# A change to a kernel

A Trainium2 kernel in raw Bass. Each change is traced through the code before it is run; then its result is given, and at the end why.

## The inputs

From the reference program:

~~~python
D_MODEL = 1024
BATCH = 1
SEQ = 256
DEPTH = 1
MOBA_HEADS = 8
MOBA_HEAD_DIM = 64
MOBA_WIDTH = MOBA_HEADS * MOBA_HEAD_DIM
MOBA_BLOCK = 256
MOBA_TOPK = 3
MOBA_QCHUNK = 16
HGRN_HEADS = 4
HGRN_EXPAND = 128
HGRN_HEAD_DIM = 128
HGRN_WIDTH = HGRN_HEADS * HGRN_EXPAND
HGRN_CHUNK = 64
IN_SIZES = (MOBA_WIDTH, MOBA_WIDTH, MOBA_WIDTH,
            HGRN_WIDTH, HGRN_WIDTH, HGRN_WIDTH, HGRN_WIDTH,
            D_MODEL, D_MODEL)
IN_COLS = sum(IN_SIZES)
PEER_HEADS = 8
PEER_NKEYS = 128
PEER_EXPERTS = PEER_NKEYS * PEER_NKEYS
PEER_KEY_DIM = 128
PEER_HALF = PEER_KEY_DIM // 2
PEER_TOPK = 16
PEER_TOKEN_CHUNK = 512
DEEPNORM_ALPHA = (2.0 * DEPTH) ** 0.25
DEEPNORM_BETA = (8.0 * DEPTH) ** -0.25
LN_EPS = 1e-5
RMS_EPS = 1e-6
kernel_name = "hybrid_moba_hgrn2_peer_deepnorm_adaln"
F32 = jnp.float32
_drawn_inputs = setup_inputs
def setup_inputs(seed: int = 0) -> dict:
    key = jax.random.key(seed)
    ks = jax.random.split(key, 20)
    D, L = D_MODEL, DEPTH
    n = jax.random.normal
    return {
        'x': n(ks[0], (BATCH, SEQ, D), F32),
        'c': n(ks[1], (BATCH, D), F32),
        'w_ada': n(ks[2], (L, D, 6 * D), F32) * (0.5 * D ** -0.5),
        'b_ada': n(ks[3], (L, 6 * D), F32) * 0.01,
        'w_in': n(ks[4], (L, D, IN_COLS), F32) * D ** -0.5,
        'w_branch_a': n(ks[5], (L, MOBA_WIDTH, D), F32) * (MOBA_WIDTH ** -0.5 * DEEPNORM_BETA),
        'w_branch_b': n(ks[6], (L, HGRN_WIDTH, D), F32) * (HGRN_WIDTH ** -0.5 * DEEPNORM_BETA),
        'w_out': n(ks[7], (L, D, D), F32) * (D ** -0.5 * DEEPNORM_BETA),
        'hgrn_lb': 1.0 + 0.1 * n(ks[8], (L + 1, HGRN_WIDTH), F32),
        'hgrn_norm_g': 1.0 + 0.01 * n(ks[9], (L, HGRN_WIDTH), F32),
        'ln1_g': 1.0 + 0.01 * n(ks[10], (L, D), F32),
        'ln1_b': 0.01 * n(ks[11], (L, D), F32),
        'peer_wq': n(ks[12], (L, D, PEER_HEADS * PEER_KEY_DIM), F32) * D ** -0.5,
        'peer_subkeys': n(ks[13], (L, PEER_HEADS, 2, PEER_NKEYS, PEER_HALF), F32) * PEER_HALF ** -0.5,
        'peer_u': n(ks[14], (L, PEER_EXPERTS, D), F32) * D ** -0.5,
        'peer_v': n(ks[15], (L, PEER_EXPERTS, D), F32) * DEEPNORM_BETA,
        'ln2_g': 1.0 + 0.01 * n(ks[16], (L, D), F32),
        'ln2_b': 0.01 * n(ks[17], (L, D), F32),
    }
def setup_inputs(seed=0):
    import zlib
    import numpy as np
    out = dict(_drawn_inputs(seed))
    spreads = {}
    factors = {'b_ada': 5.304,
     'hgrn_lb': 23.841,
     'hgrn_norm_g': 200.0,
     'ln1_g': 66.909,
     'ln1_b': 66.349,
     'ln2_g': 194.414,
     'ln2_b': 188.271,
     'w_branch_a': 2.78}
    for name, (base, spread) in spreads.items():
        noise = np.random.default_rng([zlib.crc32(name.encode()), seed]).standard_normal(out[name].shape)
        drawn = base * np.exp(spread * noise) if base else spread * noise
        out[name] = __import__('jax').numpy.asarray(drawn.astype(out[name].dtype))
    for name, factor in factors.items():
        out[name] = (out[name] * factor).astype(out[name].dtype)
    return out
~~~

## The kernel

This version passes the check below. Parts that the changes do not touch are left out, as marked.

~~~python
from contextlib import ExitStack
import concourse.bass as bass
from concourse import mybir
P = 128
F32 = mybir.dt.float32
F32R = mybir.dt.float32r
U32 = mybir.dt.uint32
I32 = mybir.dt.int32
ALU = mybir.AluOpType
ACT = mybir.ActivationFunctionType
AX = mybir.AxisListType.X
T = 256
TT = T // P
D = 1024
# ... lines 15 to 18 left out
CH = 64
NCH = T // CH
NK = 128
PH = 8
TOPK = 16
ALPHA = 2.0 ** 0.25
LN_EPS = 1e-5
RMS_EPS = 1e-6
NEG = -3.0e38
FAR = 1.0e30
HF, HQ, HI, QA, KA, VA, HGATE, GA, GB = 0, 2, 4, 6, 8, 10, 12, 14, 18
BRANCH, WOUT, WQ, NA = 22, 26, 30, 34
NATURAL = set(range(HI, HI + 2)) | set(range(HGATE, HGATE + 2)) | set(range(VA, VA + 2)) | set(range(WOUT, WQ))
DVE_EVAC = set(range(HQ, HQ + 2)) | set(range(HGATE, HGATE + 2)) | set(range(BRANCH, WQ))
NG = NK // 2
RING = 4
FIRST = 8
FW = 256 * FIRST
UP = 2 * (NA - FIRST)
VP = UP + NK
QUAD = 4
SCORES_AFTER = (0, 8, 14)
NS = 16
TD = T - NS
T1 = TD - P
QUADS = P // NS
POOL_PIECES = 22
EXP_AFTER = (8, 16, 28, 37)
NORMAL_AT = 77
INDEX_AFTER = 39
OH = T1 // 4
OH_AT = [85 + 10 * n // 7 for n in range(OH)]
GATED_AT = [OH_AT[1] - 1] + [p + 1 for p in OH_AT[1:-2:2]]
GA_U = OH_AT[0] // 2
DOT_AT = [4 + 5 * c // 2 for c in range(NS)]
GELU_AT = DOT_AT[-1] + 1
ADD_AT = [GELU_AT + 8 + 3 * c for c in range(NS)]
SPLIT_AT = 101
X1_AT = 106
# ... lines 58 to 63 stand in the diff
ADA_TILES = 3 * KC
CHUNK_SLOTS = 3
X_AT = 20
GT2_ROW, GT2_LOAD, GT2_SUM, GT2_ADD = 62, 70, 72, 112
G_ROWS = 4
ADDED = 2 * (WQ - FIRST) + 1
def lo_count(m):
    return m + 1 if m < ADDED else m
def used(b, h=1):
    return 2 * (b - FIRST) + h + 1
def evac_count(b):
    mine = b in DVE_EVAC
    return sum(1 for x in range(b + 1) if (x in DVE_EVAC) == mine)
ADA_PER_BLOCK = {9: 2, 10: 1, 11: 1, 12: 1, 13: 1, 14: 2, 15: 2, 16: 2, 17: 2, 18: 2, 20: 3, 21: 1, 22: 1, 23: 1, 27: 1, 28: 1}
assert sum(ADA_PER_BLOCK.values()) == ADA_TILES
def ada_at(b):
    first = sum(n for x, n in ADA_PER_BLOCK.items() if x < b)
    return list(range(first, first + ADA_PER_BLOCK.get(b, 0)))
def layer(nc, xT_d, x_d, c_d, ada1_d, ada3_d, w_ada_d, b_cols_d, b_ada_d, w1_d, ws_d, lb_d, norm_g_d, ln1_g_d, ln1_b_d, ln1_cols_d,
          keys_d, u_d, v_d, u_rows_d, ln2_g_d, ln2_b_d, x1_d, gates_d, out_d):
    with ExitStack() as ctx:
        base = nc.sbuf_base + (-nc.sbuf_base) % 64
        def sb(name, at, shape, dt=F32):
            return nc.alloc_sbuf_tensor_at(name, [P] + list(shape), dt, offset=base + 4 * at)
        def sem(name):
            return ctx.enter_context(nc.semaphore(name))
        raw = sb("raw", 0, [RING, 1024])
        w_hi = sb("w_hi", 4096, [RING, 1024], F32R)
        w_lo = sb("w_lo", 8192, [RING, 1024], F32R)
        a_hi = sb("a_hi", 12288, [KC, T], F32R)
        a_lo = sb("a_lo", 14336, [KC, T], F32R)
        SM, AR = 16384, 17344
        small_at = [SM]
        def small(name, n, dt=F32):
            at = small_at[0]
            small_at[0] += -(-n // 8) * 8
            assert small_at[0] <= AR
            return sb(name, at, [n], dt)
        ident = small("ident", P)
        iota = small("iota", P)
# ... lines 104 to 129 left out
        mv = small("mv", TT * 2)
        std = small("std", TT)
        rstd = small("rstd", TT)
# ... lines 133 to 226 left out
        ln2_g = sb("ln2_g", E0 + 3072, [D])
        ln2_b = sb("ln2_b", E0 + 4096, [D])
        z2 = sb("z2", E0 + 5120, [TT, D])
# ... lines 230 to 245 left out
        px_two = ctx.enter_context(nc.psum_tensor("px23", [P, 1024], F32))
        px = [bank("px0"), bank("px1"), px_two[:, 0:512], px_two[:, 512:1024]]
        p1 = [pw[0], pw[1], pv[0], pv[1], px[1], px[2], px[0], px[3]]
        def x1_columns(t, k):
            bank = pv[0] if t == 1 and k in (2, 3) else px[2 * t + k // 4]
# ... lines 251 to 279 left out
        pool_chain, dve_chain, act_chain = sem("pool_chain"), sem("dve_chain"), sem("act_chain")
# ... lines 281 to 305 left out
        out_done = sem("out_done")
# ... lines 307 to 321 left out
        var2_ready, std2_ready, rstd_ready, shift_ready, zn_ready, z2_scaled = (sem(s) for s in (
            "var2_ready", "std2_ready", "rstd_ready", "shift_ready", "zn_ready", "z2_scaled"))
# ... lines 324 to 333 left out
        def _(sp):
# ... lines 335 to 397 left out
                q = slice(n * G_ROWS * P, (n + 1) * G_ROWS * P)
                sp.dma_start(g_row[:, (n % 2) * G_ROWS:(n % 2 + 1) * G_ROWS].rearrange("p r t -> p (r t)"),
                             gates_d.rearrange("(i f) o -> i (f o)", i=P)[:, q]).then_inc(g_landed[n % 2], 16)
            table = gates_d.rearrange("(n i f) o -> n i (f o)", i=P, n=ZERO_DMAS)
            sp.wait_ge(zero_ready, 1)
            for m in range(UP, VP + NK):
                load_piece(m)
                n = POOL_ZEROS + (m - UP) // 2
                if (m - UP) % 2 and n < ZERO_DMAS:
                    sp.dma_start(table[n].rearrange("i (a f) -> i a f", f=ZERO),
                                 zero[:, :].unsqueeze(1).broadcast_to([P, NK * P // ZERO // ZERO_DMAS, ZERO])) \
                        .then_inc(gt1_bias_zero_landed, 16)
                if m == VP + 1:
                    sp.wait_ge(scattered, 16 * PH * TOPK)
                    sp.wait_ge(oh_used, OH)
                    for n in range(2):
                        load_gates(n)
                k = m - UP - 2 * INDEX_AFTER - 8
                if k == 0:
                    sp.wait_ge(sp_named, 1)
                    sp.wait_ge(gate_ready, 2 * TT)
                if 0 <= k < 2 * QUADS and k % 2 == 0:
                    q = slice(k // 2 * NS, (k // 2 + 1) * NS)
                    sp.dma_start(sp_idx[q, :], sp_place[T1:P, q]).then_inc(sp_landed, 16)
                if 0 <= k < 2 * QUADS and k % 2 == 1:
                    q = slice(k // 2 * NS, (k // 2 + 1) * NS)
                    sp.dma_start(sp_gate[q, :], gate[1][T1:P, :, :].rearrange("p h k -> p (h k)")[:, q]).then_inc(sp_landed, 16)
                r = m - VP
                if r >= 2 * G_ROWS and r % G_ROWS == 0:
                    load_gates(r // G_ROWS)
                if GT2_LOAD <= r < GT2_LOAD + 4 * KC and (r - GT2_LOAD) % 4 == 0:
                    k = (r - GT2_LOAD) // 4
                    if k == 0:
                        sp.wait_ge(piece_used, VP + GT2_ROW)
                    if k >= 2:
                        sp.wait_ge(gt2_summed, k - 1)
                    sp.dma_start(ada2[k % 2][:, :], w_ada_d[k * P:(k + 1) * P, 3 * D:4 * D]).then_inc(ada2_landed[k % 2], 16)
            for half in range(2):
                q = slice(half * 512, (half + 1) * 512)
# ... lines 437 to 445 stand in the diff
            n = [0]
            def link(ins):
                n[0] += 1
                ins.then_inc(pool_chain, 1)
                pool.wait_ge(pool_chain, n[0])
            def split_lo(m):
                pool.wait_ge(hi_ready, m + 1)
                nc.gpsimd.tensor_tensor(w_lo[:, m % RING], raw[:, m % RING], w_hi[:, m % RING].bitcast(F32), ALU.subtract) \
                    .then_inc(lo_ready, 1)
            nc.gpsimd.memset(zero[:, :], 0.0).then_inc(zero_ready, 1)
            nc.gpsimd.memset(ones_pp[:, :], 1.0)
            nc.gpsimd.memset(ones_col[:, :], 1.0).then_inc(consts, 1)
            link(nc.gpsimd.memset(ident[:, :], 0.0))
            nc.gpsimd.affine_select(out=ident[:, :], in_=ident[:, :], compare_op=ALU.not_equal, fill=1.0,
                                    base=0, pattern=[[-1, P]], channel_multiplier=1).then_inc(consts, 1)
            link(nc.gpsimd.iota(dist[:, 0:P].bitcast(I32), pattern=[[-1, P]], base=0, channel_multiplier=1))
            link(nc.gpsimd.iota(dist[:, P:3 * P].bitcast(I32), pattern=[[-1, 2 * P]], base=P, channel_multiplier=1))
            link(nc.gpsimd.tensor_copy(dist[:, :], dist[:, :].bitcast(I32)))
            link(nc.gpsimd.affine_select(out=dist[:, 0:P], in_=dist[:, 0:P], compare_op=ALU.is_ge, fill=FAR,
                                         base=0, pattern=[[-1, P]], channel_multiplier=1))
            nc.gpsimd.affine_select(out=dist[:, P:3 * P], in_=dist[:, P:3 * P], compare_op=ALU.is_ge, fill=FAR,
                                    base=P, pattern=[[-1, 2 * P]], channel_multiplier=1).then_inc(consts, 1)
            link(nc.gpsimd.iota(token[:, :].bitcast(I32), pattern=[[0, 1]], base=0, channel_multiplier=1))
            nc.gpsimd.tensor_copy(token[:, :], token[:, :].bitcast(I32))
            link(nc.gpsimd.iota(iota[:, :].bitcast(I32), pattern=[[1, P]], base=0, channel_multiplier=0))
            nc.gpsimd.tensor_copy(iota[:, :], iota[:, :].bitcast(I32)).then_inc(consts, 1)
            pool.wait_ge(mod1_ready, KC)
            link(nc.gpsimd.memset(scan_m[:, :], 1.0))
            nc.gpsimd.memset(scan_m[:, :].rearrange("p (n c) -> p n c", c=CH)[:, :, 0:1], 0.0).then_inc(consts, 1)
            nc.gpsimd.memset(aT[:, :, :, :], 0.0).then_inc(consts, 1)
            table = gates_d.rearrange("(n i f) o -> n i (f o)", i=P, n=ZERO_DMAS)
            def clear(first, last):
                for n in range(first, last):
                    pool.wait_ge(lo_ready, 4 + 46 * n // ZERO_DMAS)
                    pool.dma_start(table[n].rearrange("i (a f) -> i a f", f=ZERO),
                                   zero[:, :].unsqueeze(1).broadcast_to([P, NK * P // ZERO // ZERO_DMAS, ZERO])) \
                        .then_inc(zero_landed, 16)
            pool.wait_ge(zero_ready, 1)
            clear(0, 5)
# ... lines 485 to 499 left out
            pool.wait_ge(gt1_bias_zero_landed, 16 * (1 + ZERO_DMAS - POOL_ZEROS))
            for h in range(PH):
                if h % 4 == 0:
                    pool.wait_ge(gate_ready, h // 4 + 1)
                if h:
                    pool.wait_ge(scattered, 16 * TOPK * h)
                for k in range(TOPK):
                    nc.gpsimd.indirect_dma_start(gates_d, bass.IndirectOffsetOnAxis(ap=place[:, h, k:k + 1], axis=0),
                                                 gate[0][:, h, k:k + 1], None, compute_op=ALU.add).then_inc(scattered, 16)
            def fetch(table, x):
                nc.gpsimd.indirect_dma_start(sp_row[x % 2][:, :], None, table, bass.IndirectOffsetOnAxis(
                    ap=sp_idx[:, x % NS:x % NS + 1], axis=0)).then_inc(sp_row_landed[x % 2], 16)
            pool.wait_ge(scattered, 16 * TOPK * PH)
            pool.wait_ge(sp_landed, 32 * QUADS)
            pool.wait_ge(idxT_done, 2)
            pool.wait_ge(oh_used, OH)
            for c in range(NS):
                if c >= 2:
                    pool.wait_ge(sp_summed, c - 1)
                fetch(u_rows_d, c)
            pool.wait_ge(piece_used, VP + E_ROWS)
            pool.wait_ge(x1_spilled, 16)
            pool.dma_start(x1_b[:, :, :], x1_d.rearrange("(a p) n -> p a n", p=P)).then_inc(x1_back, 16)
            pool.dma_start(ln1_g[:, :], ln1_g_d.partition_broadcast(P)).then_inc(x1_back, 16)
            pool.dma_start(ln1_b[:, :], ln1_b_d.partition_broadcast(P)).then_inc(x1_back, 16)
            pool.dma_start(gt2_b[:, :], b_ada_d[0:1, 5 * D:6 * D].rearrange("a n -> (a n)").partition_broadcast(P)) \
                .then_inc(gt2_bias_landed, 16)
            pool.dma_start(ln2_g[:, :], ln2_g_d.partition_broadcast(P)).then_inc(end_landed, 16)
            pool.dma_start(ln2_b[:, :], ln2_b_d.partition_broadcast(P)).then_inc(end_landed, 16)
            pool.wait_ge(sp_summed, NS)
            v_rows = v_d.rearrange("j i d -> (j i) d")
            for c in range(NS):
                if c >= 2:
                    pool.wait_ge(sp_added, c)
                fetch(v_rows, NS + c)
            pool.wait_ge(end_landed, 32)
            for half in range(2):
                q = slice(half * 512, (half + 1) * 512)
                pool.wait_ge(zn_ready, half + 1)
                nc.gpsimd.tensor_tensor(z2[:, 0, q], z2[:, 0, q], ln2_g[:, q], ALU.mult).then_inc(z2_scaled, 1)
# ... lines 540 to 546 stand in the diff
                return nc.scalar.activation(out, in_, ACT.Copy, **kw)
            def split_hi(m):
                act.wait_ge(raw_landed[m % RING], 16 * (m // RING + 1))
                if m >= RING:
                    act.wait_ge(piece_used, m - RING + 1)
                if m == ADDED:
                    copy(w_lo[:, m % RING], raw[:, m % RING], scale=-1.0).then_inc(neg_ready, 1)
                copy(w_hi[:, m % RING], raw[:, m % RING]).then_inc(hi_ready, 1)
            def take_query(r):
                act.wait_ge(piece_used, used(WQ + r))
                copy(qpT[:, 2 * r:2 * r + 2], pw[r % 2][:, :].rearrange("p (c t) -> p c t", c=2)).then_inc(act_took, 1)
            act.dma_start(lb_raw[:, :], lb_d).then_inc(lb_landed, 16)
            act.dma_start(b_cols[:, :], b_cols_d).then_inc(small_landed, 16)
            act.wait_ge(c_landed, 16)
            nc.scalar.activation(c_sig[:, :], c_col[:, :], ACT.Sigmoid).then_inc(c_sig_ready, 1)
            act.wait_ge(lb_max_ready, 1)
            nc.scalar.activation(lb_e[:, :], lb_e[:, :], ACT.Exp).then_inc(lb_e_ready, 1)
            def split_hi1(c, h):
                q = slice(h * FW // 2, (h + 1) * FW // 2)
                if c == 0 and h:
                    act.wait_ge(raw1_head_landed, 16)
                else:
                    act.wait_ge(raw1_landed[c % CHUNK_SLOTS], 16 * (c // CHUNK_SLOTS + 1))
                if c >= 2:
                    act.wait_ge(chunk_used, c - 1)
                copy(hi1[c % 2][:, q], raw1[c % CHUNK_SLOTS][:, q]).then_inc(hi1_ready, 1)
            for half in range(2):
                act.wait_ge(sc_row_done, half + 1)
                copy(sc_row[:, half * 512:(half + 1) * 512], (pw[0], px[0])[half][:, :]).then_inc(sc_row_ready, 1)
            for c in range(KC):
                split_hi1(c, 0)
                act.wait_ge(x_chunk_landed[c], 16)
                act.wait_ge(mod1_ready, c + 1)
                for out in (a_hi, xT):
                    last = nc.scalar.activation(out[:, c], xT[:, c], ACT.Identity, scale=mod1[:, 2 * c + 1:2 * c + 2],
                                                bias=mod1[:, 2 * c:2 * c + 1])
                last.then_inc(h_hi_ready, 1)
                split_hi1(c, 1)
            def split_block(b):
                split_hi(2 * (b - FIRST))
# ... lines 587 to 589 left out
            for e in range(FIRST):
# ... lines 591 to 597 left out
                elif e < QA:
                    copy(vh[:, r], src[:, :]).then_inc(act_took, 1)
                else:
                    copy(qT[:, 2 * r:2 * r + 2], src[:, :].rearrange("p (c t) -> p c t", c=2), scale=DH ** -0.5).then_inc(act_took, 1)
            for b in range(FIRST + 2, NA):
# ... lines 603 to 608 left out
                if VA <= e < VA + 2:
                    r = e - VA
                    copy(va[:, :, r * 256:(r + 1) * 256], pw[s][:, :].rearrange("p (a n) -> p a n", a=TT)).then_inc(act_took, 1)
# ... lines 612 to 615 left out
                if KA <= e < KA + 2:
                    r = e - KA
                    copy(kT[:, 2 * r:2 * r + 2], pw[s][:, :].rearrange("p (c t) -> p c t", c=2)).then_inc(act_took, 1)
                if GA <= e < GA + 4:
                    r = e - GA
                    copy(sig_a[:, 2 * r:2 * r + 2], pw[s][:, :].rearrange("p (c t) -> p c t", c=2)).then_inc(act_took, 1)
# ... lines 622 to 628 left out
                if b == FIRST + 3:
                    act.wait_ge(d_ready, 2)
                    nc.scalar.activation(k_e[:, :], q_e[:, :], ACT.Exp, scale=-1.0).then_inc(act_chain, 1)
# ... lines 632 to 637 left out
                if b == 14:
                    for t, src in enumerate((pv[1], pv[0])):
# ... lines 640 to 642 left out
                        for c in range(2):
                            q = slice(c * CH, (c + 1) * CH)
                            last = copy(aT[q, t, :, c * CH:(c + 1) * CH],
                                        src[q, :].rearrange("p (h t) -> p h t", h=HG)[:, :, c * CH:(c + 1) * CH])
                        last.then_inc(aT_copied, 1)
                if b == 15:
                    for t, src in enumerate((pv[1], pv[0])):
                        act.wait_ge(kl_done, t + 1)
                        copy(kl_nat[:, t], src[:, :].rearrange("p (h t) -> p h t", h=HG)).then_inc(kl_ready, 1)
                if b == 19:
                    for t, src in enumerate((pv[1], pv[0])):
                        act.wait_ge(o_done, t + 1)
                        copy(o_nat[:, t], src[:, :]).then_inc(o_copied, 1)
# ... lines 656 to 665 left out
                if b % 2 and 0 <= j < HEADS // 2:
# ... lines 667 to 669 left out
                    for x in range(2):
                        last = copy(pT[:, x], px[2 + x][:, 0:3 * P])
# ... lines 672 to 676 left out
                if b % 2 == 0 and 0 <= j < HEADS // 2:
                    act.wait_ge(pv_done, j + 1)
                    for t in range(TT):
                        last = copy(yaT[:, j, t * P:(t + 1) * P], px[2 + t][:, 3 * P:4 * P])
                    last.then_inc(ya_copied, 1)
                if b == 20:
                    act.wait_ge(ada_done, KC)
                    act.wait_ge(consts, 1)
                    copy(ones_r1[:, :], ones_pp[:, :])
                    copy(acc_hi[:, :], acc[:, :]).then_inc(gt1_ready, 1)
                if b == 21:
                    for t, src in enumerate((pv[1], pv[0])):
                        act.wait_ge(ybT_done, t + 1)
                        last = copy(y_hi[:, 4:8, t * P:(t + 1) * P], src[:, :].rearrange("p (h t) -> p h t", h=HG))
                    last.then_inc(act_hi, 1)
                if b == 22:
                    act.wait_ge(ya_copied, HEADS // 2)
                    copy(y_hi[:, 0:4], yaT[:, :, :]).then_inc(act_hi, 1)
# ... lines 695 to 697 left out
                if BRANCH <= e < BRANCH + 4:
                    r = e - BRANCH
                    act.wait_ge(mix_ready, r + 1)
                    copy(m_hi[:, 2 * r:2 * r + 2], mix[:, :].rearrange("p (c t) -> p c t", c=2)).then_inc(m_hi_ready, 1)
# ... lines 702 to 704 left out
                if e == WOUT + 3:
# ... lines 706 to 708 left out
                    def h2_columns(t, ks):
                        for k in ks:
                            last = nc.scalar.activation(h2f[:, k, t * P:(t + 1) * P], x1_columns(t, k),
                                                        ACT.Identity, scale=mod2[:, KC + k:KC + k + 1], bias=mod2[:, k:k + 1])
                        return last
                    def h2_hi(t, half):
                        q = slice(half * 4, half * 4 + 4)
                        copy(a_hi[:, q, t * P:(t + 1) * P], h2f[:, q, t * P:(t + 1) * P]).then_inc(h2_hi_ready, 1)
                    root(0)
                    act.wait_ge(shift1_ready, 1)
                    for half in range(2):
                        q = slice(half * 512, (half + 1) * 512)
                        nc.scalar.activation(x1[:, 0, q], x1[:, 0, q], ACT.Identity, scale=rstd[:, 0:1], bias=shift1[:, :]) \
# ... lines 722 to 748 left out
            def split_w(v):
# ... lines 750 to 752 left out
                copy(ws_hi[:, v % RING, 0:TD], W[:, v]).then_inc(wsplit_hi, 1)
            def take_upper(n):
                act.wait_ge(oh_used, n + 1)
                row, t = OH_AT[n] // 2 * 2, TD - 4 * n - 4
                if n % 2:
                    if n >= 3:
                        act.wait_ge(g_lower_taken, n - 1)
                    ins = copy(g_part[:, :, :], px_two[:, :].rearrange("p (t a j) -> p a t j", t=4, a=2)[:, 1])
                else:
                    ins = copy(W[:, row:NK, t:t + 4], px[n // 2 % 2][:, :].rearrange("p (t j) -> p j t", t=4)[:, row:NK])
                ins.then_inc(g_upper_taken, 1)
            def gated(n):
# ... lines 765 to 768 left out
                for y in range(4):
                    for x, part in enumerate((g_hi[:, :].bitcast(F32), g_lo)):
                        last = copy(oh_g[:, y, x], oh[:, 1, y].bitcast(F32), scale=part[:, t + y:t + y + 1])
                last.then_inc(oh_gated, 1)
            for g in range(NG):
# ... lines 774 to 782 left out
                if g == INDEX_AFTER + 1:
                    act.wait_ge(idxT_done, 1)
                    copy(idx[:, :, :], pv[1][:, 0:3 * P].rearrange("p (a t) -> p a t", a=3)).then_inc(idx_ready, 1)
                    copy(g_hi[:, :], pv[1][:, 2 * P:3 * P]).then_inc(idx_ready, 1)
# ... lines 787 to 794 left out
                if left < TD:
                    last = nc.scalar.activation(src[:, :, left:TD], src[:, :, left:TD], ACT.Gelu)
                last.then_inc(u_out, 1)
                split_hi(UP + 2 * g + 5)
                if 2 * g + 1 in OH_AT:
                    take_upper(OH_AT.index(2 * g + 1))
                if 2 * g + 1 in GATED_AT:
                    gated(2 * GATED_AT.index(2 * g + 1) + 1)
                for n in range(2 * TT):
                    if g == EXP_AFTER[n]:
                        h = slice(n % 2 * 4, n % 2 * 4 + 4)
                        act.wait_ge(best_ready, n + 1)
                        if n == 3:
                            copy(ident_r[:, :], ident[:, :])
                            for wide, part in ((rep_hi, a_hi), (rep_lo, a_lo)):
                                copy(wide[:, :, :, :], part[:, :, TD:T].unsqueeze(2).broadcast_to([P, KC, QUADS, NS]))
                        nc.scalar.activation(gate[n // 2][:, h], gate[n // 2][:, h], ACT.Exp).then_inc(gate_exp, 1)
            for v in range(NK - RING):
                split_hi(VP + v + RING)
                split_w(v + RING)
                if v == SPLIT_AT:
                    act.wait_ge(sp_added, NS + 1)
                    copy(sel_r[:, P - 32:P], sel[:, :])
                    copy(sp_hi[:, :], sp_acc[:, :]).then_inc(sp_added, 1)
                if v == SPLIT_AT + 3:
                    act.wait_ge(gt2_summed, KC)
                    copy(ones_r[:, :], ones_pp[:, :])
                    copy(gt2_hi[:, :], gt2_acc[:, :]).then_inc(gt2_summed, 1)
                if v == GELU_AT:
                    act.wait_ge(sp_summed, NS)
                    nc.scalar.activation(sp_w[:, :], sp_w[:, :], ACT.Gelu).then_inc(sp_summed, 1)
            nc.scalar.activation(warm[:, :], ones_col[:, :], ACT.Sqrt)
            for t in range(TT):
                act.wait_ge(var2_ready, t + 1)
                nc.scalar.activation(std[:, t:t + 1], std[:, t:t + 1], ACT.Sqrt).then_inc(std2_ready, 1)
                if t == 0:
                    act.wait_ge(shift_ready, 1)
                    for half in range(2):
                        nc.scalar.activation(z2[:, 0, half * 512:(half + 1) * 512], px[half][:, :], ACT.Identity,
# ... lines 834 to 840 stand in the diff
                for x, (lh, ll, rh, rl) in enumerate(pairs):
                    nc.tensor.matmul(out, lh, rh, start=start and x == 0, stop=False)
                    nc.tensor.matmul(out, lh, rl, start=False, stop=False)
                    last = nc.tensor.matmul(out, ll, rh, start=False, stop=stop and x == len(pairs) - 1)
                return last
            def weights(m):
                return w_hi[:, m % RING], w_lo[:, m % RING]
            def columns_piece(m, out, act_chunk=0, chunks=KC, cols=P, halves=None, x_hi=a_hi, x_lo=a_lo):
                hi, lo = (w.rearrange("p (k c) -> p k c", k=chunks) for w in weights(m))
                if halves is not None:
                    for half in range(2):
                        pe.wait_ge(h2_lo_ready, 2 * half + 2)
                        last = three(out, [(hi[:, k], lo[:, k], a_hi[:, k], a_lo[:, k])
                                           for k in range(half * KC // 2, (half + 1) * KC // 2)], start=half == 0, stop=half == 1)
                        if half == 0:
                            keep(3, pw[1])
                    last.then_inc(piece_used, 1)
                    return
                for c in range(cols // P):
                    q = slice(c * P, (c + 1) * P)
                    last = three(out[:, c * T:(c + 1) * T],
                                 [(hi[:, k, q], lo[:, k, q], x_hi[:, act_chunk + k], x_lo[:, act_chunk + k])
                                  for k in range(chunks)])
                last.then_inc(piece_used, 1)
            def rows_piece(b, h, x_hi, x_lo, late=False):
                hi, lo = (w.rearrange("p (k c) -> p k c", k=KC // 2) for w in weights(2 * (b - FIRST) + h))
                for t in range(TT):
                    q = slice(t * P, (t + 1) * P)
                    for ks in (range(2), range(2, 4)):
                        if late and t == 0 and ks[0]:
                            pe.wait_ge(m_lo_ready, 4)
                        last = three(pw[b % 2][:, t * T:(t + 1) * T],
                                     [(x_hi[:, 4 * h + k, q], x_lo[:, 4 * h + k, q], hi[:, k], lo[:, k]) for k in ks],
                                     start=h == 0 and t == 0 and ks[0] == 0, stop=h == 1 and t == 1 and ks[0] == 2)
                last.then_inc(piece_used, 1)
            def rows_block(b, x_hi, x_lo):
                for t, bk in enumerate((pw[b % 2], pv[b % 2])):
                    q = slice(t * P, (t + 1) * P)
                    for h in range(2):
# ... lines 880 to 919 left out
            keep(6, px[3])
            pe.wait_ge(sc_ready, 1)
            for k in range(KC):
                last = nc.tensor.matmul((pw[0], px[0])[k // 4][:, (k % 4) * P:(k % 4 + 1) * P],
# ... lines 924 to 926 left out
            keep(20, px[3])
# ... lines 928 to 939 left out
            def after(b):
# ... lines 941 to 984 left out
                def products(j):
# ... lines 986 to 988 left out
                    for q, k, o in ((slice(0, P), slice(0, P), slice(0, P)), (slice(P, T), slice(0, T), slice(P, 3 * P))):
                        for x in range(2):
                            r = slice(x * DH, (x + 1) * DH)
                            last = nc.tensor.matmul(px[x][:, o], qT[r, j, q], kT[r, j, k], start=True, stop=True)
                    last.then_inc(s_done, 1)
                def transposes(j):
# ... lines 995 to 998 left out
                    for x in range(2):
                        for y in range(3):
                            q = slice(y * P, (y + 1) * P)
                            last = nc.tensor.transpose(px[2 + x][:, q], prob[:, x, q], ident[:, :])
                    last.then_inc(pT_done, 1)
                def values(j):
                    pe.wait_ge(pT_ready, j + 1)
                    pe.wait_ge(act_took, evac_count(VA + 1))
                    for t, a, y in ((0, 0, 0), (1, 0, 1), (1, 1, 2)):
                        for x in range(2):
                            v = slice((2 * j + x) * DH, (2 * j + x + 1) * DH)
                            last = nc.tensor.matmul(px[2 + t][x * DH:(x + 1) * DH, 3 * P:4 * P], va[:, a, v],
# ... lines 1011 to 1026 left out
                if b == WOUT - 1:
                    pe.wait_ge(gt1_ready, 2)
                    pe.wait_ge(pT_ready, HEADS // 2)
                    for half in range(2):
                        q = slice(half * 512, (half + 1) * 512)
                        nc.tensor.matmul(px[half][:, :], ones_r1[:, :], acc_hi[:, q], start=True, stop=False)
                        last = nc.tensor.matmul(px[half][:, :], ones_r1[:, :], acc_lo[:, q], start=False, stop=True)
# ... lines 1034 to 1068 left out
            def scores(n):
# ... lines 1070 to 1074 left out
                for h in range(QUAD):
                    for a in range(2):
                        r = slice(a * DH, (a + 1) * DH)
                        last = nc.tensor.matmul(px[2 * u + a][:, h * P:(h + 1) * P], qpT[r, QUAD * u + h, t * P:(t + 1) * P],
# ... lines 1079 to 1106 left out
            def one_hots(n):
                if n % 2:
# ... lines 1109 to 1111 left out
                    for y in range(4):
                        last = nc.tensor.matmul(px[2 + y // 2][:, y % 2 * T:(y % 2 + 1) * T], oh[:, 0, y],
                                                oh_g[:, y].rearrange("p a j -> p (a j)"), start=True, stop=True)
                else:
# ... lines 1116 to 1119 left out
                    for y in range(4):
                        last = nc.tensor.matmul(px[n // 2 % 2][:, y * P:(y + 1) * P], oh_i[:, y], oh_j[:, y],
# ... lines 1122 to 1136 left out
            def v_part(v, t, halves=(0, 1)):
# ... lines 1138 to 1140 left out
                for x, (l, r) in enumerate(((ws_hi, hi), (ws_hi, lo), (ws_lo, hi))):
                    for half in halves:
                        last = nc.tensor.matmul(px[2 * t + half][:, :], l[:, v % RING, q], r[:, half * 512:(half + 1) * 512],
# ... lines 1144 to 1163 left out
            for half in range(2):
                for part in (sp_hi, sp_lo):
                    nc.tensor.matmul(px[2 + half][:, :], sel_r[:, :], part[:, half * 512:(half + 1) * 512],
# ... lines 1167 to 1181 left out
        def _(dve):
            v = nc.vector
            chain = {"n": 0, "at": None}
            def link(ins):
                chain["n"] += 1
                ins.then_inc(dve_chain, 1)
                dve.wait_ge(dve_chain, chain["n"] if chain["at"] is None else chain["at"] + chain["n"])
# ... lines 1189 to 1191 left out
            def split_lo(m):
                dve.wait_ge(hi_ready, m + 1)
                v.tensor_tensor(w_lo[:, m % RING], raw[:, m % RING], w_hi[:, m % RING].bitcast(F32), ALU.subtract).then_inc(lo_ready, 1)
# ... lines 1195 to 1207 left out
            def split_lo1(c, h):
# ... lines 1209 to 1212 left out
                v.tensor_tensor(lo1[c % 2][:, q], raw1[c % CHUNK_SLOTS][:, q], hi1[c % 2][:, q].bitcast(F32), ALU.subtract) \
# ... lines 1214 to 1224 left out
            def h_lo(c):
                dve.wait_ge(h_hi_ready, c + 1)
                v.tensor_tensor(a_lo[:, c], xT[:, c], a_hi[:, c].bitcast(F32), ALU.subtract).then_inc(h_lo_ready, 1)
# ... lines 1228 to 1231 left out
            mark(v.tensor_tensor(lb_e[:, :].rearrange("p (a h) -> p a h", a=2), lb_raw[:, :].rearrange("p (a h) -> p a h", a=2),
                                 lb_max[:, :].unsqueeze(1).broadcast_to([P, 2, HG]), ALU.subtract), lb_max_ready, 1)
# ... lines 1234 to 1248 left out
            for b in range(FIRST, NA):
                j = (b - 13) // 2
                if b % 2 and 0 <= j < HEADS // 2:
# ... lines 1252 to 1256 left out
                    for x in range(2):
                        ins = v.scalar_tensor_tensor(prob[:, x], dist[:, :], -(2.0 ** (-8.0 * (2 * j + x + 1) / HEADS)),
                                                     px[x][:, 0:3 * P], ALU.mult, ALU.add)
# ... lines 1260 to 1294 left out
                if b == FIRST + 2:
# ... lines 1296 to 1300 left out
                    v.tensor_tensor(q_e[:, :].rearrange("p (n c) -> p n c", c=CH), bc,
                                    bc[:, :, CH // 2:CH // 2 + 1].broadcast_to(full), ALU.subtract).then_inc(d_ready, 1)
                    v.tensor_tensor(k_l[:, :].rearrange("p (n c) -> p n c", c=CH),
                                    bc[:, :, CH - 1:CH].broadcast_to(full), bc, ALU.subtract).then_inc(d_ready, 1)
# ... lines 1305 to 1346 left out
                if b == 21:
                    dve.wait_ge(act_hi, 1)
                    for t, src in enumerate((pv[1], pv[0])):
                        q = slice(t * P, (t + 1) * P)
                        last = v.tensor_tensor(y_lo[:, 4:8, q], src[:, :].rearrange("p (h t) -> p h t", h=HG),
                                               y_hi[:, 4:8, q].bitcast(F32), ALU.subtract)
                    last.then_inc(act_lo, 1)
                if b == 21:
                    dve.wait_ge(gt1_ready, 1)
                    v.tensor_tensor(acc_lo[:, :], acc[:, :], acc_hi[:, :].bitcast(F32), ALU.subtract).then_inc(gt1_ready, 1)
                if b == 22:
                    dve.wait_ge(act_hi, 2)
                    v.tensor_tensor(y_lo[:, 0:4], yaT[:, :, :], y_hi[:, 0:4].bitcast(F32), ALU.subtract).then_inc(act_lo, 1)
                if BRANCH <= e < BRANCH + 4:
# ... lines 1361 to 1371 left out
                    mark(v.tensor_tensor(m_lo[:, q].rearrange("p c t -> p (c t)"), mix[:, :],
                                         m_hi[:, q].rearrange("p c t -> p (c t)").bitcast(F32), ALU.subtract), m_lo_ready, r + 1)
# ... lines 1374 to 1377 left out
                if b == WOUT + 1:
                    dve.wait_ge(gt1_done, 1)
                    dve.wait_ge(gt1_bias_zero_landed, 16)
                    v.tensor_tensor(gt1[:, 0:512], px[0][:, :], gt1[:, 0:512], ALU.add)
                    mark(v.tensor_tensor(gt1[:, 512:1024], px[1][:, :], gt1[:, 512:1024], ALU.add), gt1_ready, 3)
# ... lines 1383 to 1404 left out
                if e == WQ - 1:
                    q = slice(3 * 256, 4 * 256)
                    def tile(t):
# ... lines 1408 to 1415 left out
                        link(v.bn_aggr(mv[:, 2 * t:2 * t + 2], bn[:, 24 * t:24 * t + 24]))
                        v.tensor_scalar(std[:, t:t + 1], mv[:, 2 * t + 1:2 * t + 2], LN_EPS, None, ALU.add).then_inc(var_ready, 1)
                    def inverse(t):
                        dve.wait_ge(std_ready, t + 1)
                        link(v.reciprocal(rstd[:, t:t + 1], std[:, t:t + 1]))
                    def h2_lo(t, half):
                        k = slice(half * 4, half * 4 + 4)
                        dve.wait_ge(h2_hi_ready, 2 * half + t + 1)
                        v.tensor_tensor(a_lo[:, k, t * P:(t + 1) * P], h2f[:, k, t * P:(t + 1) * P],
                                        a_hi[:, k, t * P:(t + 1) * P].bitcast(F32), ALU.subtract).then_inc(h2_lo_ready, 1)
                    tile(0)
                    inverse(0)
                    v.scalar_tensor_tensor(shift1[:, :], mv[:, 0:1], -1.0, rstd[:, 0:1], ALU.mult, ALU.mult).then_inc(shift1_ready, 1)
                    tile(1)
                    inverse(1)
                    def normalise(n):
                        v.tensor_scalar(x1[:, 1, n], x1[:, 1, n], mv[:, 2:3], rstd[:, 1:2], ALU.subtract, ALU.mult) \
# ... lines 1433 to 1460 left out
            def scored(i):
                return [px[2 * (i // QUAD % 2) + a][:, (i % QUAD) * P:(i % QUAD + 1) * P] for a in range(2)]
# ... lines 1463 to 1524 left out
            def gates(t, n):
                h = slice(4 * n, 4 * n + 4)
                need(at["last"])
                v.tensor_tensor(gate[t][:, h], best[t][:, h], best[t][:, h, 0:1].broadcast_to([P, 4, TOPK]), ALU.subtract) \
# ... lines 1529 to 1542 left out
            def one_hots(n):
                t = T1 - 4 * n - 4
                if n == 0:
                    dve.wait_ge(idx_ready, 2)
                    v.tensor_tensor(g_lo[:, :], idx[:, 2], g_hi[:, :].bitcast(F32), ALU.subtract)
# ... lines 1548 to 1562 left out
            def take_lower(n):
# ... lines 1564 to 1573 left out
                else:
                    dve.wait_ge(u_out, OH_AT[n] // 2)
                    ins = v.tensor_tensor(w, px[n // 2 % 2][:, :].rearrange("p (t j) -> p j t", t=4)[:, 0:rows], w, ALU.mult)
# ... lines 1577 to 1622 left out
            def split_w(r):
# ... lines 1624 to 1626 left out
                v.tensor_tensor(ws_lo[:, r % RING, 0:TD], W[:, r], ws_hi[:, r % RING, 0:TD].bitcast(F32), ALU.subtract).then_inc(wsplit_lo, 1)
# ... lines 1628 to 1654 left out
            for r in range(RING, NK):
# ... lines 1656 to 1690 left out
                if r == SPLIT_AT + 4:
                    dve.wait_ge(sp_added, NS + 2)
                    v.memset(sel_r[:, 0:P - 32].bitcast(F32), 0.0)
                    v.tensor_tensor(sp_lo[:, :], sp_acc[:, :], sp_hi[:, :].bitcast(F32), ALU.subtract).then_inc(sp_added, 1)
                if r == GT2_ADD - 2:
                    dve.wait_ge(gt2_summed, KC + 1)
                    v.tensor_tensor(gt2_lo[:, :], gt2_acc[:, :], gt2_hi[:, :].bitcast(F32), ALU.subtract).then_inc(gt2_summed, 1)
                if r == GT2_ADD + 4:
                    dve.wait_ge(gt2_done, 1)
                    dve.wait_ge(gt2_bias_landed, 16)
                    for half in range(2):
                        q = slice(half * 512, (half + 1) * 512)
                        ins = v.tensor_tensor(gt2_b[:, q], pw[half][:, :], gt2_b[:, q], ALU.add)
                    ins.then_inc(gt2_added, 1)
                    dve.wait_ge(gt2_added, 1)
                if X1_AT <= r < X1_AT + 4:
                    t = (r - X1_AT) % TT
                    dve.wait_ge(x1_back, 48)
                    if r < X1_AT + TT:
                        link(v.tensor_tensor(x1_b[:, t], x1_b[:, t], ln1_g[:, :], ALU.mult))
                    else:
                        link(v.tensor_tensor(x1_b[:, t], x1_b[:, t], ln1_b[:, :], ALU.add))
            dve.wait_ge(end_landed, 32)
            def residual(t, half):
                y, q = px[2 * t + half], slice(half * 512, (half + 1) * 512)
                dve.wait_ge(y_done, 2 * t + half + 1)
                link(v.tensor_tensor(y[:, :], y[:, :], gt2_b[:, q], ALU.mult))
                link(v.scalar_tensor_tensor(y[:, :], x1_b[:, t, q], ALPHA, y[:, :], ALU.mult, ALU.add))
                i = (2 * t + half) * 6
                return v.bn_stats(bn[:, i:i + 6], y[:, :])
            def variance(t):
                link(v.bn_aggr(mv[:, 2 * t:2 * t + 2], bn[:, 12 * t:12 * t + 12]))
                v.tensor_scalar(std[:, t:t + 1], mv[:, 2 * t + 1:2 * t + 2], LN_EPS, None, ALU.add).then_inc(var2_ready, 1)
            residual(0, 0)
            link(residual(0, 1))
            variance(0)
            dve.wait_ge(std2_ready, 1)
            link(v.reciprocal(rstd[:, 0:1], std[:, 0:1]))
            v.scalar_tensor_tensor(shift[:, :], mv[:, 0:1], -1.0, rstd[:, 0:1], ALU.mult, ALU.mult).then_inc(shift_ready, 1)
# ... lines 1730 to 1740 stand in the diff
    import numpy as np
    import concourse.bacc as bacc
    from concourse.bass_utils import run_bass_kernel_spmd
    a = {k: np.asarray(x) for k, x in inputs.items()}
    def columns(w):
        n = w.shape[1] // 256
        return w.reshape(KC, P, n, 2, P).transpose(2, 1, 3, 0, 4).reshape(n, P, 2048)
    def rows(w):
        n = w.shape[1] // 256
        return w.reshape(KC, P, n, 256).transpose(2, 1, 0, 3).reshape(n, P, 2048)
    w_in = a["w_in"][0]
    cuts = np.cumsum([512] * 7 + [1024])
    qa, ka, va, hq, hf, hi, hg, ga, gb = np.split(w_in, cuts, axis=1)
    br = [a[k][0].reshape(HG, P, 4, 256).transpose(2, 1, 0, 3).reshape(4, P, 1, 1024) for k in ("w_branch_a", "w_branch_b")]
    w1 = np.concatenate([hf, hq, hi, qa], axis=1).reshape(KC, P, FW)
    ada1, ada3 = (a["w_ada"][0][:, q:q + 2 * D].reshape(D, 2, KC, P).transpose(2, 3, 1, 0) for q in (0, 3 * D))
    ws = np.concatenate([columns(ka), rows(va), rows(hg),
                         columns(ga), columns(gb), np.concatenate(br, axis=2).reshape(4, P, 2048),
                         rows(a["w_out"][0]), columns(a["peer_wq"][0])])
    u = a["peer_u"][0].reshape(P, NG, 2, KC, P).transpose(1, 4, 2, 3, 0).reshape(NG, P, 2048)
    v = a["peer_v"][0].reshape(P, NK, D).transpose(1, 0, 2)
    u_rows = a["peer_u"][0].reshape(P, NK, D).transpose(1, 0, 2).reshape(NK * P, D)
    arrays = {
        "xT": a["x"][0].T, "x": a["x"][0], "c": a["c"][0].reshape(KC, P).T, "ada1": ada1, "ada3": ada3, "w_ada": a["w_ada"][0][:, 2 * D:],
        "b_cols": a["b_ada"][0, 0:2 * D].reshape(2, KC, P).transpose(2, 1, 0).reshape(P, 2 * KC), "b_ada": a["b_ada"],
        "w1": w1, "ws": ws, "lb": a["hgrn_lb"].reshape(2, HG, P).transpose(2, 0, 1).reshape(P, 2 * HG),
        "norm_g": a["hgrn_norm_g"][0], "ln1_g": a["ln1_g"][0], "ln1_b": a["ln1_b"][0],
        "ln1_cols": np.concatenate([y.reshape(KC, P).T for y in (a["ln1_b"][0], a["ln1_g"][0], a["b_ada"][0, 3 * D:4 * D],
                                                                 a["b_ada"][0, 4 * D:5 * D])], axis=1),
        "keys": a["peer_subkeys"][0].transpose(1, 3, 0, 2).reshape(P, PH, NK),
        "u": u, "v": v, "u_rows": u_rows, "ln2_g": a["ln2_g"][0], "ln2_b": a["ln2_b"][0],
    }
    arrays = {"in_" + k: np.ascontiguousarray(x) for k, x in arrays.items()}
    nc = bacc.Bacc("TRN2", target_bir_lowering=False, num_devices=1)
    args = [nc.dram_tensor(k, x.shape, mybir.dt.from_np(x.dtype), kind="ExternalInput").ap() for k, x in arrays.items()]
    args.append(nc.dram_tensor("x1_spill", (T, D), F32).ap())
    args.append(nc.dram_tensor("gates_spill", (NK * P * P, 1), F32).ap())
    args.append(nc.dram_tensor("out_0", (T, D), F32, kind="ExternalOutput").ap())
    layer(nc, *args)
    r = run_bass_kernel_spmd(nc, [arrays], core_ids=[0])
    return r.results[0]["out_0"].reshape(1, T, D)
~~~

## The check

Each version is built for the chip and then run in the instruction-level simulator with its race detector on. The run must end, and the outputs must be finite and agree with the reference within bounds. A version can fail by a data race, a semaphore race, a deadlock, NaN or inf, wrong values, a read of memory that it has not written, or a refusal by the build. The simulator fills memory that was never written with NaN and refuses most reads of bytes that still belong to an earlier tile.

## Change 1, to the kernel above

~~~diff
--- before.py
+++ after.py
@@ -58,6 +58,7 @@
 ZERO = 256
 ZERO_DMAS = 16
 POOL_ZEROS = 7
+Z_CUT = 352
 def taken(g):
     return sum(1 for p in OH_AT if p // 2 <= g)
 ADA_W, ADA_SLOTS = 1024, 4
@@ -437,9 +438,9 @@
                 sp.wait_ge(z2_scaled, 2 * half + 2)
                 sp.dma_start(out_d[0:P, q], z2[:, 0, q]).then_inc(out_done, 16)
             sp.wait_ge(z2_ready, 1)
-            sp.dma_start(out_d[P:2 * P, 512:1024], z2[:, 1, 512:1024]).then_inc(out_done, 16)
+            sp.dma_start(out_d[P:2 * P, Z_CUT:1024], z2[:, 1, Z_CUT:1024]).then_inc(out_done, 16)
             sp.wait_ge(z2_scaled, 5)
-            sp.dma_start(out_d[P:2 * P, 0:512], z2[:, 1, 0:512]).then_inc(out_done, 16)
+            sp.dma_start(out_d[P:2 * P, 0:Z_CUT], z2[:, 1, 0:Z_CUT]).then_inc(out_done, 16)
             sp.wait_ge(out_done, 64)
         @block.gpsimd
         def _(pool):
@@ -540,7 +541,7 @@
                 pool.wait_ge(z2_scaled, 2 * half + 1)
                 nc.gpsimd.tensor_tensor(z2[:, 0, q], z2[:, 0, q], ln2_b[:, q], ALU.add).then_inc(z2_scaled, 1)
             pool.wait_ge(zn_ready, 3)
-            nc.gpsimd.tensor_tensor(z2[:, 1, 0:512], z2[:, 1, 0:512], ln2_b[:, 0:512], ALU.add).then_inc(z2_scaled, 1)
+            nc.gpsimd.tensor_tensor(z2[:, 1, 0:Z_CUT], z2[:, 1, 0:Z_CUT], ln2_b[:, 0:Z_CUT], ALU.add).then_inc(z2_scaled, 1)
         @block.scalar
         def _(act):
             def copy(out, in_, **kw):
@@ -834,7 +835,7 @@
                                              scale=rstd[:, 0:1], bias=shift[:, :]).then_inc(zn_ready, 1)
                 else:
                     act.wait_ge(rstd_ready, 1)
-                    copy(z2[:, 1, 0:512], px[2][:, :], scale=rstd[:, 1:2]).then_inc(zn_ready, 1)
+                    copy(z2[:, 1, 0:Z_CUT], px[2][:, 0:Z_CUT], scale=rstd[:, 1:2]).then_inc(zn_ready, 1)
         @block.tensor
         def _(pe):
             def three(out, pairs, start=True, stop=True):
@@ -1730,11 +1731,13 @@
             residual(1, 0)
             link(residual(1, 1))
             variance(1)
-            v.scalar_tensor_tensor(px[2][:, :], px[2][:, :], mv[:, 2:3], ln2_g[:, 0:512], ALU.subtract, ALU.mult)
+            link(v.scalar_tensor_tensor(px[2][:, :], px[2][:, :], mv[:, 2:3], ln2_g[:, 0:512], ALU.subtract, ALU.mult))
             dve.wait_ge(std2_ready, 2)
             v.reciprocal(rstd[:, 1:2], std[:, 1:2]).then_inc(rstd_ready, 1)
             dve.wait_ge(rstd_ready, 1)
             link(v.scalar_tensor_tensor(px[3][:, :], px[3][:, :], mv[:, 2:3], ln2_g[:, 512:1024], ALU.subtract, ALU.mult))
+            dve.wait_ge(zn_ready, 3)
+            link(v.scalar_tensor_tensor(z2[:, 1, Z_CUT:512], px[2][:, Z_CUT:512], rstd[:, 1:2], ln2_b[:, Z_CUT:512], ALU.mult, ALU.add))
             v.scalar_tensor_tensor(z2[:, 1, 512:1024], px[3][:, :], rstd[:, 1:2], ln2_b[:, 512:1024], ALU.mult, ALU.add) \
                 .then_inc(z2_ready, 1)
 def kernel(**inputs):
~~~

### Trace

1. The hunks in order.
- `Z_CUT = 352` is a new module constant.
- Sync queue: the last two stores of token tile 1 are cut at column 352 in place of 512; waits `z2_ready >= 1` and `z2_scaled >= 5` are unchanged, and so is `out_done` 64.
- Pool: the last `ln2_b` add covers `z2[:, 1, 0:352]` in place of 0:512.
- Scalar: the copy `px[2]` to `z2[:, 1]` covers 0:352, with `scale=rstd[:, 1:2]`, incrementing `zn_ready`.
- Vector: the `px[2]` instruction is now inside `link`; a new `dve.wait_ge(zn_ready, 3)` and a new linked instruction write `z2[:, 1, 352:512]` from `px[2][:, 352:512]`, before the final one that increments `z2_ready`.

2. Column coverage of tile 1. Pool finishes 0:352, the new Vector instruction finishes 352:512, the last Vector instruction finishes 512:1024. Stores cover 352:1024 and 0:352. The union is 0:1024 with no overlap. `Z_CUT` is defined at module level, before any use, and no printed line reuses the name.

3. Values. Vector's `px[2] = (px[2] - mv[:, 2:3]) * ln2_g[:, 0:512]`. The new line computes `px[2] * rstd + ln2_b` over 352:512. Scalar computes `Copy(px[2] * rstd)` for 0:352 and Pool adds `ln2_b[:, 0:352]`. Both give the layer norm of that row: mean at `mv[:, 2:3]`, the first column of `mv[:, 2t:2t+2]` with t = 1. Gain and bias columns match the output columns.

4. Can `zn_ready` reach 3 before Scalar's tile 1 copy? Scalar increments: the loop `for half in range(2)` at t == 0 gives 1 and 2, and the t == 1 copy gives 3. All three come from one engine, in its in-order queue. Three is the total, so the wait for 3 can be met only when all have completed. No other incrementer is printed. Pool waits on the same semaphore at 1, 2 and 3; a second waiter does no harm since nothing clears it.

5. Deadlock question: Vector now waits for Scalar. Scalar's copy needs `std2_ready`/`var2_ready` and `rstd_ready >= 1`. `act.wait_ge(var2_ready, t + 1)` with t = 1 is met by `variance(1)`, which Vector issues earlier. Scalar's Sqrt then gives `std2_ready` 2; Vector's reciprocal increments `rstd_ready`, earlier in Vector order than the new wait. Scalar's t = 0 part waits `shift_ready`, given by Vector before `residual(1, 0)`. So Scalar's copy does not wait for anything after the new wait. Nor does Vector's new wait need Pool. No cycle.

6. The `px[2]` ordering between Vector and Scalar. Before the diff, Scalar's read relied on `rstd_ready`, which sits on the reciprocal after the unlinked `px[2]` write. Now `link` makes Vector wait for completion of that write through `dve_chain` before the reciprocal starts, so `rstd_ready >= 1` orders the write before Scalar's read. This is stricter than before. Bank collision: Scalar's read of `px[2]` 0:352 and Vector's read of `px[2]` 352:512 touch one bank in the same quadrants, which the Trainium skill's PSUM page names as a collision even for two reads of disjoint columns. The wait `dve.wait_ge(zn_ready, 3)` comes between: Scalar's read has completed when the increment fires. That closes the collision.

7. `px[2]` and `px[3]` come from one tensor, `px_two`, 1024 wide: `px_two[:, 0:512]` and `px_two[:, 512:1024]`, each 2 KiB, thus one bank each. Vector's `px[3]` instruction runs while Scalar reads `px[2]`: different banks. The pairing of Vector on `px[3]` against Scalar on `px[2]` stood in the old code too, and the skill's bank-by-bank rule clears it by the facts, provided `px_two` starts at a bank boundary; a 4 KiB tensor used as matmul outputs of one bank per half must do so.

8. The `link` count. `link` increments `chain["n"]` and waits `dve_chain >= n` or `at + n` where `chain["at"]` is set. Adding two links raises n by two late in the stream. Does any other engine wait on an absolute `dve_chain` value? The printed lines show none after this point, and Vector's added links come at the end of its program, after every earlier count. `chain["at"]` starts as None and no printed line sets it to anything else; the `px[3]` link in the same place uses the same function, and its number simply becomes one greater. Each link's increment is followed by its own wait, so the only outstanding one is its own.

9. Same-engine reads by the new Vector instruction. It reads `px[2]`, written by the linked write; `rstd[:, 1:2]`, closed by `dve.wait_ge(rstd_ready, 1)`; `ln2_b[:, 352:512]`, loaded by Pool's DMA and closed by `dve.wait_ge(end_landed, 32)`, 32 being the total of the two DMAs at 16 each. Pool's `ln2_b` reads run alongside: reads only.
The final instruction reads `px[3]`, whose linked write finished earlier.

10. Operand legality. `scalar_tensor_tensor` takes in0 = `px[2][:, 352:512]` (PSUM), scalar `rstd` pointer (SBUF), in1 = `ln2_b` (SBUF). One tensor input is in PSUM, within the VectorE limit of one. Output is fp32 SBUF. Shapes are [128, 160] everywhere. Starts are at 352 * 4 = 1408 bytes, aligned. All start at partition 0, so the quadrant hazard does not arise. Scalar's copy has [128, 352] both sides. `z2` is `[TT, D]`, so index `[:, 1, 352:512]` is in range.

11. Is `z2[:, 1, 352:512]` free at that moment? `z2` sits at `E0 + 5120` in a region with earlier tenants whose lines are left out. Scalar wrote 0:512 of that row before, after `rstd_ready`; Vector wrote 512:1024. The new writer runs after `zn_ready` 3, so it comes after Scalar's own tile 1 copy, whose place in time is not earlier than the old write; anything ordered before the old Scalar write through Scalar's stream is inherited through this wait. Nothing else touches 352:512 then: Scalar stops at 352, Pool stops at 352.

12. The stores. The 352:1024 store waits for `z2_ready >= 1`, carried by the last Vector instruction. Must the 352:512 write have completed? It is `link`ed, so Vector waits on `dve_chain` for its completion before issuing the last instruction. So `z2_ready` covers both. The second store waits `z2_scaled >= 5`: Pool increments are mult, add for half 0 (1, 2), mult, add for half 1 (3, 4), then the tile 1 add (5). All from Pool; no other incrementer is printed. A question is whether the five can be met out of order: each half's add waits `z2_scaled >= 2 * half + 1`, half 1's mult can start while half 0's add runs, and 5 is the total, so reaching it needs all. That is unchanged.
The `out_done` sum is 2 + 2 stores at 16 each, 64, as waited.

13. Pool's add reads Scalar's 0:352 behind `zn_ready >= 3`, written completely by then. Pool writes `z2[:, 1, 0:352]` while Vector writes 352:512 and the store reads 352:1024: disjoint bytes. The DRAM targets are disjoint as well.

14. Weighing: no fault was met. The riskiest new access is Vector's read of `px[2][:, 352:512]` in the bank that Scalar reads; `dve.wait_ge(zn_ready, 3)` closes it. The left-out lines hold the earlier tenants of `z2`; nothing printed points to trouble there. The forecast is that the version passes.

Verdict before the run: it passes the check (chance of passing: 93 in 100).

### Result

The version passed the check.

## Why change 1 passed

A near version failed with a data race:

~~~text
PsumBankConflict: PSUM bank conflict (core 0): Activation READ(px23) and the earlier DVE READ(px23) both use PSUM bank 4, partitions 0-31, and nothing orders them: the earlier instruction is DVE instruction #1358 and engine Activation is only synchronized with DVE instructions through #1357.
[cut]
~~~

From that version to this one:

~~~diff
--- before.py
+++ after.py
@@ -1736,6 +1736,7 @@
             v.reciprocal(rstd[:, 1:2], std[:, 1:2]).then_inc(rstd_ready, 1)
             dve.wait_ge(rstd_ready, 1)
+            link(v.scalar_tensor_tensor(px[3][:, :], px[3][:, :], mv[:, 2:3], ln2_g[:, 512:1024], ALU.subtract, ALU.mult))
+            dve.wait_ge(zn_ready, 3)
             link(v.scalar_tensor_tensor(z2[:, 1, Z_CUT:512], px[2][:, Z_CUT:512], rstd[:, 1:2], ln2_b[:, Z_CUT:512], ALU.mult, ALU.add))
-            link(v.scalar_tensor_tensor(px[3][:, :], px[3][:, :], mv[:, 2:3], ln2_g[:, 512:1024], ALU.subtract, ALU.mult))
             v.scalar_tensor_tensor(z2[:, 1, 512:1024], px[3][:, :], rstd[:, 1:2], ln2_b[:, 512:1024], ALU.mult, ALU.add) \
                 .then_inc(z2_ready, 1)
~~~

The change makes two engines read one PSUM bank late in the kernel. Scalar reads `px[2][:, 0:Z_CUT]`, and Vector's new instruction reads `px[2][:, Z_CUT:512]`. The columns are disjoint, but the bank and the partitions are the same. The PSUM page gives the rule: any two of TensorE, ScalarE and VectorE on one bank and quadrant at once collide, two reads included, whichever columns they touch.

The line that keeps it right is `dve.wait_ge(zn_ready, 3)`. Scalar gives `zn_ready` 1 and 2 in the t == 0 halves and 3 on its tile 1 copy, so 3 means that the copy's read is complete before Vector reads the bank.

The near version lacks that wait and runs the new read directly after `dve.wait_ge(rstd_ready, 1)`. Its message names an Activation READ of `px23` against an earlier DVE READ of `px23` in bank 4, with Activation synchronized with DVE only through #1357. The blamed #1358 is likely the new `z2[:, 1, Z_CUT:512]` instruction, the first Vector one after the reciprocal that increments `rstd_ready`; the message does not print the source lines.

The move of the `px[3]` instruction ahead of the wait is not what orders the pair, since it works on the other half of `px_two`.

The trace in hindsight. The forecast was right. Step 6 decided it: it named the read against read on one bank at disjoint columns and closed it with `dve.wait_ge(zn_ready, 3)`, and step 4 showed that only the tile 1 copy can bring the count to 3. The near run confirms that the collision is real to the checker without that wait.



Step 11 rested partly on left-out lines for the earlier tenants of `z2`; step 7 assumed that `px_two` begins at a bank boundary. The pass settles these for the simulator only; a chip was not run.

To carry over. When work on one PSUM bank is divided by columns between ScalarE and VectorE, check for a wait that orders the two accesses, even if both only read, because the bank and quadrant decide and not the columns.
